# A change to a kernel

A Trainium2 kernel in raw Bass. Each change is traced through the code before it is run; then its result is given, and at the end why.

## The inputs

From the reference program:

~~~python
D_MODEL = 1024
BATCH = 1
SEQ = 512
DEPTH = 1
GRID_W = 64
CTX_LEN = 256
F_GROUPS = 4
F_GROUP_DIM = 128
F_WIDTH = F_GROUPS * F_GROUP_DIM
DN_HEADS = 8
DN_HEAD_DIM = 128
DN_WIDTH = DN_HEADS * DN_HEAD_DIM
DN_CHUNK = 64
SHORT_CONV = 5
N_DIR = 2
N_BRANCH = 2
COL_A = 0
COL_B = COL_A + N_DIR * DN_HEADS
COL_K = COL_B + N_DIR * DN_HEADS
COL_V = COL_K + DN_WIDTH
COL_Q = COL_V + DN_WIDTH
COL_Z = COL_Q + DN_WIDTH
COL_F = COL_Z + DN_WIDTH
COL_G = COL_F + F_WIDTH
IN_COLS = COL_G + N_BRANCH * D_MODEL
PEER_HEADS = 8
PEER_N_KEYS = 128
PEER_EXPERTS = PEER_N_KEYS * PEER_N_KEYS
PEER_KEY_DIM = 256
PEER_TOPK = 16
PEER_TOKEN_BLOCK = 128
N_MOD = 6
DEEPNORM_ALPHA = (2 * DEPTH) ** 0.25
DEEPNORM_BETA = (8 * DEPTH) ** -0.25
LN_EPS = 1e-6
RMS_EPS = 1e-6
L2_EPS = 1e-6
kernel_name = "hybrid_fnet_deltanet_peer_dit_layer"
_drawn_inputs = setup_inputs
def setup_inputs(seed: int = 0) -> dict:
    key = jax.random.key(seed)
    ks = jax.random.split(key, 20)
    def nrm(k, shape, s):
        return jax.random.normal(k, shape, jnp.float32) * s
    dir_shape = (DEPTH, N_DIR, DN_HEADS)
    dt = jnp.exp(jax.random.uniform(ks[9], dir_shape, jnp.float32, math.log(1e-3), math.log(1e-1)))
    return {
        'x': nrm(ks[0], (BATCH, SEQ, D_MODEL), 1.0),
        'c': nrm(ks[1], (BATCH, D_MODEL), 1.0),
        'ctx': nrm(ks[2], (BATCH, CTX_LEN, D_MODEL), 1.0),
        'c_ctx': nrm(ks[3], (D_MODEL,), 1.0),
        'w_ada': nrm(ks[4], (DEPTH, D_MODEL, N_MOD * D_MODEL), 0.5 * D_MODEL ** -0.5),
        'b_ada': nrm(ks[5], (DEPTH, N_MOD * D_MODEL), 0.02),
        'w_in': nrm(ks[6], (DEPTH, D_MODEL, IN_COLS), D_MODEL ** -0.5),
        'conv_w': nrm(ks[7], (DEPTH, SHORT_CONV, 3 * DN_WIDTH), SHORT_CONV ** -0.5),
        'a_log': jnp.log(jax.random.uniform(ks[8], dir_shape, jnp.float32, 1.0, 16.0)),
        'dt_bias': dt + jnp.log(-jnp.expm1(-dt)),
        'dn_norm_w': 1.0 + nrm(ks[10], (DEPTH, DN_HEAD_DIM), 0.02),
        'w_four': nrm(ks[11], (DEPTH, F_WIDTH, D_MODEL), F_WIDTH ** -0.5),
        'w_dn': nrm(ks[12], (DEPTH, DN_WIDTH, D_MODEL), DN_WIDTH ** -0.5),
        'w_out': nrm(ks[13], (DEPTH, D_MODEL, D_MODEL), DEEPNORM_BETA * D_MODEL ** -0.5),
        'ln_g': 1.0 + nrm(ks[14], (DEPTH, 2, D_MODEL), 0.02),
        'ln_b': nrm(ks[15], (DEPTH, 2, D_MODEL), 0.02),
        'peer_w_query': nrm(ks[16], (DEPTH, D_MODEL, PEER_HEADS * PEER_KEY_DIM), D_MODEL ** -0.5),
        'peer_sub_keys': nrm(ks[17], (DEPTH, PEER_HEADS, 2, PEER_N_KEYS, PEER_KEY_DIM // 2),
                             (PEER_KEY_DIM // 2) ** -0.5),
        'peer_u': nrm(ks[18], (DEPTH, PEER_EXPERTS, D_MODEL), D_MODEL ** -0.5),
        'peer_v': nrm(ks[19], (DEPTH, PEER_EXPERTS, D_MODEL), DEEPNORM_BETA * PEER_HEADS ** -0.5),
    }
def setup_inputs(seed=0):
    import zlib
    import numpy as np
    out = dict(_drawn_inputs(seed))
    spreads = {}
    factors = {'ctx': 8.0,
     'c_ctx': 8.0,
     'b_ada': 6.666,
     'a_log': 5.816,
     'dt_bias': 3.064,
     'dn_norm_w': 8.0}
    for name, (base, spread) in spreads.items():
        noise = np.random.default_rng([zlib.crc32(name.encode()), seed]).standard_normal(out[name].shape)
        drawn = base * np.exp(spread * noise) if base else spread * noise
        out[name] = __import__('jax').numpy.asarray(drawn.astype(out[name].dtype))
    for name, factor in factors.items():
        out[name] = (out[name] * factor).astype(out[name].dtype)
    return out
~~~

## The kernel

This version passes the check below. Parts that the changes do not touch are left out, as marked.

~~~python
import math
from contextlib import ExitStack
import numpy as np
import concourse.bass as bass
from concourse import mybir
F32 = mybir.dt.float32
F32R = mybir.dt.float32r
U32 = mybir.dt.uint32
ACT = mybir.ActivationFunctionType
ALU = mybir.AluOpType
AX = mybir.AxisListType
P = 128
D = 1024
KB = D // P
SEQ, CTX, GRID_W = 512, 256, 64
LAT = SEQ // P
# ... lines 17 to 22 left out
TAPS = 5
LEVELS = 7
HB = P // 2
FG = 4
PH, PK, TOPK = 8, 128, 16
ALPHA = 2.0 ** 0.25
LN_EPS = 1e-6
RMS_EPS = 1e-6
L2_EPS = 1e-6
FAR = -1.0e30
GTOK = 64
TK_N = 24
CD_N, CD_EXP = 56, 48
V_LOAD = 8
RADIX = SEQ // P
LINE = 512
N_IT = PK // (2 * V_LOAD) - 1
G_PARTS = 4
G_STORE = (0, 2, 4, 5)
GL_PARTS, GQ_PARTS = 2, 3
FACTOR_PARTS = GL_PARTS + GQ_PARTS
T_HEAD = 0
T_F = T_HEAD + 4 * H
T_FOUR = T_F + FG
T_MERGE = T_FOUR + 4
T_OUT = T_MERGE + 3 * KB
T_QUERY = T_OUT + 2 * KB
T_RAW = T_OUT + 4
U_Q = PH
T_U = T_QUERY + 2 * PH + U_Q
T_V = T_U + PK - U_Q
T_ALL = T_V + PK
DT = SEQ - P
U_CD = (15, 14, 14, 14)
E_LATE = 2
X_CD = U_Q
X_G = X_CD + sum(U_CD)
# ... lines 60 to 66 stand in the diff
XO_BANK = ((2, 3), *V_BANK)
def raw_slot(n):
    return n % 2 if n < T_RAW else n % RAW
def raw_loads(n):
    if n < T_RAW:
        return n // 2 + 1
    return (T_RAW // 2 if n % RAW < 2 else 0) + (n - T_RAW) // RAW + 1
RING = 4
RAW = 4
ADA_FIRST = 2 * KB
ADA_ALL = 6 * KB
ADA_W = 512
ADA_K = 2
C_ID = 0
C_U = C_ID + P
C_NEG = C_U + 2 * P
C_LVL = C_NEG + 2 * P
C_IDH = C_LVL + LEVELS * HB
C_ONE = C_IDH + P
C_IOTA = C_ONE + P
C_DFT = C_IOTA + P
C_SEL = C_DFT + 3 * P
C_ALL = C_SEL + 2
ADA_G = 4
def constants():
    c = np.zeros((P, C_ALL), np.float32)
    r = np.arange(P)
    c[:, C_ID:C_ID + P] = np.eye(P)
    j, i = r[:, None], r[None, :]
    c[:, C_U:C_U + P] = j <= i
    c[:, C_U + P:C_U + 2 * P] = j >= i
    c[:, C_NEG:C_NEG + P] = np.where(j <= i, 0.0, FAR)
    c[:, C_NEG + P:C_NEG + 2 * P] = np.where(j >= i, 0.0, FAR)
    for lv in range(LEVELS):
        s = 1 << lv
# ... lines 102 to 118 left out
def bc(ap, n):
    shape = [int(s) for s in ap.shape]
    return ap.unsqueeze(len(shape)).to_broadcast([*shape, n])
def rep(ap, n):
    shape = [int(s) for s in ap.shape]
    return ap.unsqueeze(1).to_broadcast([shape[0], n, *shape[1:]])
# ... lines 125 to 137 left out
def layer_kernel(nc, A):
    stack = ExitStack()
    with stack:
# ... lines 141 to 144 left out
        bank = [stack.enter_context(nc.psum_tensor(f"bank{i}", [P, 512], F32)) for i in range(2)]
# ... lines 146 to 158 left out
        hole_i = buf.branch()("hole_i", [KB, SEQ])
        lat_hi = buf("lat_hi", [KB, SEQ], F32R)
        hole_j = buf.branch()("hole_j", [KB, SEQ])
# ... lines 162 to 182 left out
        after = buf.branch()
# ... lines 184 to 279 left out
        e_dot = spent("e_dot", [P])
# ... lines 281 to 283 left out
        eidT = after("eidT", [3, DT])
        gu = after("gu", [4, DT])
# ... lines 286 to 305 left out
        gs = after.branch()("gs", [2, P, GTOK])
        gc_dram = nc.dram_tensor("gc_dram", (H, NU * P), F32, kind="Internal").ap()
        g_dram = nc.dram_tensor("g_dram", (DT // GTOK, P, PK, GTOK), F32, kind="Internal").ap()
        x1_dram = nc.dram_tensor("x1_dram", (LAT, P, D), F32, kind="Internal").ap()
        gu_dram = nc.dram_tensor("gu_dram", (PK, P, DT), F32, kind="Internal").ap()
        top = buf.branch()
        top.at = (nc.sbuf_usable_end - 4 * (ROWS + 1) * D) // 32 * 32
        assert max(keys.at, after.at + 4 * 2 * P * GTOK) <= top.at
        after.facing(weights)
        c_hi = after("c_hi", [4, DT], F32R)
        c_lo = after("c_lo", [4, DT], F32R)
        cf = after("cf", [2, DT])
        gl = [m("gl%d" % j, [V_LOAD, DT]) for j, m in enumerate((after, spare))]
        gq = [m("gq%d" % j, [DT // GTOK, V_LOAD, GTOK]) for j, m in enumerate((after, spare))]
# ... lines 320 to 322 left out
        rows = top("rows", [ROWS, D])
# ... lines 324 to 431 left out
        e_free = sem("e_free")
        row_id = sem("row_id")
        row_in = sems("row_in", ROWS // 2)
        row_used = sem("row_used")
# ... lines 436 to 440 left out
        oh_i_done = sem("oh_i_done")
        oh_j_done = sem("oh_j_done")
# ... lines 443 to 471 left out
        def pairs(t, lv, c0, n, p0=0, np_=P):
            s = 1 << lv
            return bass.AP(t[:, :, :, :].tensor, p0 * NDIR * NCH * HB + c0 * HB,
# ... lines 475 to 477 left out
        def per_head(t, h):
            return t[:, bass.ds(h * NU, NU)]
        def one(t, h, u):
            return t[:, bass.ds(h * NU + u, 1)]
# ... lines 482 to 490 left out
        P_KIND = (0, 0, 1, 1, 2)
# ... lines 492 to 505 left out
        def _(sp_):
# ... lines 507 to 560 left out
            with sp_.Fori(0, H - 1) as h:
# ... lines 562 to 575 left out
            with sp_.Fori(2, mid) as i:
# ... lines 577 to 581 left out
            with sp_.Fori(mid, (T_RAW - T_F) // 2) as i:
# ... lines 583 to 596 left out
            with sp_.Fori(1, (PK - U_Q) // 4 - 2) as i:
# ... lines 598 to 600 left out
            def load_gl(q, slot, part):
                n = V_LOAD // GL_PARTS
                own = slice(part * n, (part + 1) * n)
                src = gu_dram.rearrange("(q i) p t -> q p i t", i=V_LOAD)
                sp_.dma_start(gl[slot][:, own, :], src[q, :, own, :]).then_inc(v_full[slot], 16)
            def load_gq(q, slot, part):
                n = DT // GTOK // GQ_PARTS
                own = slice(part * n, (part + 1) * n)
                src = g_dram.rearrange("g j (q i) t -> q j g (i t)", i=V_LOAD)
                sp_.dma_start(gq[slot][:, own, :, :].rearrange("p g i t -> p g (i t)"),
                              src[q, :, own, :]).then_inc(v_full[slot], 16)
# ... lines 612 to 616 left out
            for j in range(2):
                sp_.wait_ge(gs_st[j], DT // GTOK // 2 * G_PARTS * 16)
# ... lines 619 to 647 left out
            with sp_.Fori(1, N_IT) as r_:
# ... lines 649 to 658 left out
        def _(act):
# ... lines 660 to 674 left out
            for k in range(KB):
# ... lines 676 to 679 left out
                nc.scalar.activation(hm[:, k % 2, CTX:], bank[k % 2][:, :], ACT.Identity, bias=mods[:, k, 0:1],
                                     scale=mods[:, KB + k, 0:1]).then_inc(hin_mod, 1)
# ... lines 682 to 698 left out
            def middle_tap(n, o):
# ... lines 700 to 704 left out
                nc.scalar.activation(cv[:, o % 2, 0:size], bank[P_BANK[o]][:, 0:size], ACT.Copy,
                                     scale=cwm[:, P_KIND[o]:P_KIND[o] + 1]).then_inc(center, 1)
# ... lines 707 to 712 left out
            def square_q(n):
                act.wait_ge(sq_sum, n)
                act.wait_ge(silu, n * 5 + 5)
                nc.scalar.activation(sqq[:, :], qT[:, :], ACT.Square, scale=math.sqrt(RMS_EPS * P)).then_inc(sq_done, 1)
# ... lines 717 to 720 left out
            def identity_x(n):
                act.wait_ge(mx_mm, n * 14)
                nc.scalar.copy(Xh[:, :, :, :].rearrange("p d c n -> p (d c) n"), rep(ident_h, NU)).then_inc(id_done, 1)
            def identity_xt(n):
                act.wait_ge(xtt_mm, n * 12)
                act.wait_ge(xt_done, n * 18)
                nc.scalar.copy(XTh[:, :, :, :].rearrange("p d c n -> p (d c) n"), rep(ident_h, NU)).then_inc(id_done, 1)
            def zero_xt():
                nc.scalar.activation(XT[:, :, :, :].rearrange("p d c n -> p (d c) n"), rep(ident, NU), ACT.Copy,
                                     scale=0.0).then_inc(id_done, 1)
# ... lines 731 to 736 left out
            def silu_z(n):
                act.wait_ge(proj, n * 6 + 6)
                nc.scalar.activation(flat3(dn[:, bass.ds(n, 1), :]), bank[P_BANK[Z_LAT]][:, :], ACT.Silu).then_inc(z_done, 1)
# ... lines 740 to 746 left out
            def values(n, chunks, src):
# ... lines 748 to 751 left out
                for i, c in enumerate(chunks):
                    nc.scalar.activation(Vt[:, c, :], src[:, i * P:(i + 1) * P], ACT.Copy,
                                         scale=invr[:, c:c + 1]).then_inc(vev, 1)
            def square_o(h):
                act.wait_ge(o_done, h + 1)
                act.wait_ge(ssqo, h)
                nc.scalar.activation(sqo_t[:, :], bank[2][:, :], ACT.Square, scale=1.0 / math.sqrt(P)).then_inc(sqo, 1)
# ... lines 759 to 839 left out
            with act.Fori(1, H - 1) as h:
# ... lines 841 to 884 left out
            with act.Fori(0, 2) as i:
                for m in range(4):
# ... lines 887 to 892 left out
                    nc.scalar.copy(mg_hi[:, bass.ds(i * 4 + m, 1), :], ma[:, 2:3, :]).then_inc(mgh, 1)
# ... lines 894 to 905 left out
            def modulate(dst, src, k):
                nc.scalar.activation(dst, src, ACT.Identity, bias=mods[:, 3 * KB + k, 0:1],
                                     scale=mods[:, 4 * KB + k, 0:1]).then_inc(hin_mod, 1)
# ... lines 909 to 929 left out
            def act_u(i, per, x):
                act.wait_ge(a_mm, i * per + (x + 1))
                act.wait_ge(gu_st[x % 4], i * (per * 4) + x // 4 * 16 + 16)
                nc.scalar.activation(gu[:, x % 4, :], bank[6 + x % 2][:, 0:DT], ACT.Gelu).then_inc(gelu, 1)
            def act_u_kept(x):
                act.wait_ge(a_mm, x + 1)
                nc.scalar.activation(gl[0][:, x - (PK - V_LOAD), :], bank[6 + x % 2][:, 0:DT],
# ... lines 937 to 939 left out
                act.wait_ge(s_mm, s + 1)
                nc.scalar.copy(sc[:, s % 2, :, :].rearrange("p a b -> p (a b)"), bank[4 + s % 2][:, :]).then_inc(s_ev, 1)
            for i in range(2):
                for j in range(PH):
                    act.wait_ge(q_mm, i * PH + (j + 1))
                    nc.scalar.copy(qq[:, j % RING, :], bank[j % 2][:, :]).then_inc(q_ev, 1)
                    if i + j:
                        keep_scores(i * PH + j - 1)
                    hi_n(T_QUERY + RING + 3 * (j // 2) + j % 2, i, 12)
                    if j % 2:
                        act_u(i, 4, j // 2)
                        hi_n(T_QUERY + RING + 3 * (j // 2) + 2, i, 12)
            keep_scores(2 * PH - 1)
            def keep_experts(b):
                act.wait_ge(e_tr, b)
                nc.scalar.copy(eidT[:, :, b * P - P:b * P],
                               bank[4][:, 0:3 * P].rearrange("p (a b) -> p a b", a=3)).then_inc(e_free, 1)
            def soft(b):
                for j in range(U_CD[b]):
                    if b > 1 and j == E_LATE:
                        keep_experts(b - 1)
                    act_u(0, 0, X_CD + sum(U_CD[:b]) + j)
                    hi_n(T_U + RING + sum(U_CD[:b]) + j)
                    if j == 8:
                        act.wait_ge(cd, b * CD_N + CD_EXP)
                        nc.scalar.activation(bf[5][:, :, :], bf[4][:, :, :], ACT.Exp).then_inc(cd_exp, 1)
            act.wait_ge(s_ev, 2 * PH)
            nc.scalar.copy(bank[5][:, 0:P], iota).then_inc(e_free, 1)
            for b in range(LAT):
                soft(b)
            keep_experts(LAT - 1)
            def store_g(i, j, part):
                n = PK // G_PARTS
                own = slice(part * n, (part + 1) * n)
# ... lines 974 to 979 stand in the diff
                    for z in range(2):
# ... lines 981 to 986 stand in the diff
                    nc.scalar.activation(gu[:, x % 4, :], bank[6 + x % 2][:, 0:DT], ACT.Gelu).then_inc(gelu, 1)
                    n = T_U + x - U_Q + RING
                    act.wait_ge(raw_full[raw_slot(n)], i * (2 * GTOK // 8 // RAW * 16) + raw_loads(n) * 16)
# ... lines 990 to 1000 stand in the diff
            def first_factors():
                own_gu = gu_dram.rearrange("(q i) p t -> q p i t", i=V_LOAD)[0]
                own_g = g_dram.rearrange("g j (q i) t -> q j g (i t)", i=V_LOAD)[0]
                for part in range(GL_PARTS):
                    n = V_LOAD // GL_PARTS
                    own = slice(part * n, (part + 1) * n)
                    act.dma_start(gl[1][:, own, :], own_gu[:, own, :]).then_inc(v_full[1], 16)
                for part in range(GQ_PARTS):
                    n = DT // GTOK // GQ_PARTS
                    own = slice(part * n, (part + 1) * n)
                    act.dma_start(gq[1][:, own, :, :].rearrange("p g i t -> p g (i t)"),
                                  own_g[:, own, :]).then_inc(v_full[1], 16)
            for x in range(X_END, PK):
                if x == PK - V_LOAD:
                    for j in range(2):
                        act.wait_ge(gs_st[j], DT // GTOK // 2 * G_PARTS * 16)
                if x == PK - 4:
                    act.dma_start(gb2[:, 0, :], A["ln"][1].partition_broadcast(P)).then_inc(ld_gb, 16)
                    act.dma_start(gb2[:, 1, :], A["ln"][3].partition_broadcast(P)).then_inc(ld_gb, 16)
                if x < PK - V_LOAD:
                    act_u(0, 0, x)
                else:
                    act_u_kept(x)
                if x == PK - 1:
                    first_factors()
                hi_n(T_U - U_Q + x + RING)
                if x - X_END < G_PARTS:
                    store_g(DT // GTOK // 2 - 1, 1, x - X_END)
                if x >= PK - 4:
                    act_c(0, x - (PK - 4))
            def act_v(i, y):
                act.wait_ge(v_mm, i * 4 + (y + 1))
                act_c(i * 4, y + 4)
                hi_n(T_V + RING + y, i, 4)
            for y in range(4):
                act_v(0, y)
                if y == 0:
                    act.wait_ge(row_used, P)
                    nc.scalar.activation(e_act[:, :], e_dot[:, :], ACT.Gelu).then_inc(dot_act, 1)
            with act.Fori(1, PK // 4 - 1) as i:
                for y in range(4):
                    act_v(i, y)
            for t in range(LAT - 1):
                act.wait_ge(ln_rstd, 2 * LAT + 1 + t + 1)
                if t == LAT - 2:
                    act.wait_ge(ln_rstd, 2 * LAT + 1 + LAT)
                    for i in range(2):
                        nc.scalar.activation(xo[:, t, i * 512:(i + 1) * 512], bank[XO_BANK[t][i]][:, :], ACT.Identity,
                                             bias=shift, scale=rstd[:, t:t + 1]).then_inc(ln_out, 1)
                    break
                for i in range(2):
                    act.wait_ge(ln_gain, 2 * LAT + 2 * t + i + 1)
                    nc.scalar.activation(xo[:, t, i * 512:(i + 1) * 512], bank[XO_BANK[t][i]][:, :], ACT.Copy,
                                         scale=rstd[:, t:t + 1]).then_inc(ln_out, 1)
        @block.gpsimd
        def _(pool):
# ... lines 1057 to 1077 left out
            def normalise(f):
# ... lines 1079 to 1082 left out
                nc.gpsimd.tensor_mul(rst[:, :, :], bc(rno[:, :], P), rep(ones, LAT)).then_inc(rst_done, 1)
# ... lines 1084 to 1087 left out
            def inverse(h, fin):
# ... lines 1089 to 1092 left out
                nc.gpsimd.tensor_mul(kS[:, :].rearrange("p (c n) -> p c n", n=P), kT[:, :].rearrange("p (c n) -> p c n", n=P),
                                     rep(ones, NCH)).then_inc(kd_done, 1)
# ... lines 1095 to 1098 left out
                for d in range(NDIR):
                    nc.gpsimd.tensor_mul(units(Kd)[:, :, d, :, :], Kn[:, :, :].rearrange("p (g c) n -> p g c n", g=NG),
                                         bc(kd_scale[:, :, d, :], P)).then_inc(kd_done, 1)
# ... lines 1102 to 1112 left out
            with pool.Fori(1, H - 1) as h:
# ... lines 1114 to 1122 left out
            with pool.Fori(1, (T_RAW - T_F) // 4 - 1) as i:
# ... lines 1124 to 1131 left out
                pool.wait_ge(hin_hi, 2 * KB + g + 1)
                nc.gpsimd.tensor_sub(lat_lo[:, 2 * g:2 * g + 2, 0:2 * P], h2[:, 2 * g:2 * g + 2, :],
                                     lat_hi[:, 2 * g:2 * g + 2, 0:2 * P].bitcast(F32)).then_inc(part_lo, 1)
            lo(0, T_QUERY - 3, 0)
            root(0, 0)
            lo(1, T_QUERY - 2, 1)
            root(1, 1)
            lo(2, T_QUERY - 1, 2)
            root(2, 0)
            lo(3, T_QUERY, 3)
            root(3, 1)
            root(4, 2)
            lo(0, T_QUERY + 1, 0)
            root(5, 2)
            for g in range(KB // 2):
                early_low(g)
                if g == 1:
                    root(6, 3)
            root(7, 3)
            lo(1, T_QUERY + 2, 1)
            def fetch(q):
                if q == 0:
                    pool.wait_ge(row_id, 1)
                if q >= ROWS and q % 2 == 0:
                    pool.wait_ge(row_used, q - ROWS + 2)
                table = A["peer_u"] if q < P else A["peer_v"]
                nc.gpsimd.indirect_dma_start(rows[:, q % ROWS, :], None, table,
                                             bass.IndirectOffsetOnAxis(ap=e_row[:, q % P:q % P + 1], axis=0)
                                             ).then_inc(row_in[q % ROWS // 2], 16)
            def tile_of(q):
                u = T_U - U_Q + RING + 2
                n = q - ROWS
                if q < ROWS:
                    return u + X_CD + U_CD[0] - 3 + q // 2
                if n < DOT_G:
                    return u + X_CD + U_CD[0] + 2 + n * U_CD[1] // DOT_CD
                if n < DOT_END:
                    return u + X_G + (n - DOT_G) * 4 // DOT_T
                if n < P:
                    return u + X_END + (n - DOT_END) * (PK - X_END) // (P - DOT_END)
                return T_V + n - P + RING + 1
            q = 0
            for n in range(T_QUERY + 2, T_ALL):
                if n < T_V + RING:
                    lo(n % RING, n + 1, raw_slot(n))
                while q < 2 * P and tile_of(q) <= n:
                    fetch(q)
                    q += 1
            for q in range(q, 2 * P):
                fetch(q)
            def last_root(t):
                pool.wait_ge(ln_var, 2 * LAT + 1 + t + 1)
                nc.gpsimd.tensor_tensor(rstd[:, t:t + 1], vare[:, t:t + 1], nhalf[:, 0:1], ALU.pow).then_inc(ln_rstd, 1)
            def last_bias(t):
                pool.wait_ge(ld_gb, 64)
                pool.wait_ge(ln_out, NCH + LAT + 2 * t + 2)
                nc.gpsimd.tensor_add(xo[:, t, :], xo[:, t, :], gb2[:, 1, :]).then_inc(ln_bias, 1)
            last_root(0)
            last_bias(0)
            last_root(1)
            last_bias(1)
            last_root(2)
            pool.wait_ge(ln_rstd, 2 * LAT + 1 + LAT - 1)
            nc.gpsimd.tensor_scalar(shift, mv[:, LAT - 2, 0:1], rstd[:, LAT - 2:LAT - 1], -1.0,
                                    ALU.mult, ALU.mult).then_inc(ln_rstd, 1)
            pool.wait_ge(ln_out, NCH + LAT + 2 * (LAT - 2) + 2)
            nc.gpsimd.tensor_mul(xo[:, LAT - 2, :], xo[:, LAT - 2, :], gb2[:, 0, :]).then_inc(ln_bias, 1)
            last_root(3)
            pool.wait_ge(ln_bias, 2 * LAT + LAT - 1)
            last_bias(2)
        @block.vector
        def _(dve):
            steps = [0]
            def link(ins):
                steps[0] += 1
# ... lines 1207 to 1223 left out
            def scales(a, b):
                return nc.vector.scalar_tensor_tensor(
                    mods[:, a:b, :], bank[7][:, 2 * a:2 * b].rearrange("p (a b) -> p a b", b=2), 1.0,
                    bc(b_ada[:, a:b], 2), ALU.add, ALU.add).then_inc(mods_done, 1)
# ... lines 1228 to 1235 left out
            nc.vector.tensor_tensor(mods[:, 0:KB, :], bank[7][:, 0:2 * KB].rearrange("p (a b) -> p a b", b=2),
                                    bc(b_ada[:, 0:KB], 2), ALU.add)
# ... lines 1238 to 1257 left out
            def over_units(t, d):
                return bc(bc(t[:, d * H:(d + 1) * H], NG), 2)
# ... lines 1260 to 1288 left out
            def conv_of(h, o):
# ... lines 1290 to 1293 left out
                def weight(t):
                    return cw[:, t, bass.ds(h + kind * H, 1)]
# ... lines 1296 to 1307 left out
            def middle_weights(n):
                dve.wait_ge(center, n * 5)
                own = cw[:, TAPS // 2, :].rearrange("p (k h) -> p k h", k=3)
                nc.vector.tensor_copy(cwm[:, :].unsqueeze(2), own[:, :, bass.ds(n, 1)]).then_inc(mid_w, 1)
# ... lines 1312 to 1324 left out
            def key_norms(n):
                dve.wait_ge(invr_done, n)
                for c in (2, 3, 4, 5, 0, 1):
                    dve.wait_ge(kk, n * 3 + (1 if c >= CT else 2))
                    nc.vector.scalar_tensor_tensor(kk_diag[:, c, :], key_product(c), 1.0, ident, ALU.mult, ALU.mult,
                                                   accum_out=rk[:, c:c + 1]).then_inc(diag_sum, 1)
# ... lines 1331 to 1346 left out
            def first_masked(n, g):
                dve.wait_ge(lt, (n + 1) * (NG + NCH))
                for z in range(2):
                    nc.vector.tensor_tensor(W[half(z), 3 * g:3 * g + 3, :], Lt[half(z), 3 * g:3 * g + 3, half(z)],
                                            rep(cst[half(z), C_LVL:C_LVL + HB], 3), ALU.mult).then_inc(mask_t, 1)
# ... lines 1352 to 1361 left out
            def attention(h, c):
# ... lines 1363 to 1365 left out
                nc.vector.scalar_tensor_tensor(att[:, g, :, half], rep(bank[1][:, c * P:(c + 1) * P], NDIR),
# ... lines 1367 to 1371 left out
            def gate_output(f):
                dve.wait_ge(z_done, f + 1)
                dve.wait_ge(sqo, f + 1)
                o_h = flat3(dn[:, bass.ds(f, 1), :])
                nc.vector.scalar_tensor_tensor(o_h, bank[2][:, :], nrm_w[:, 0:1], o_h, ALU.mult, ALU.mult).then_inc(out_done, 1)
            def scale_output(f):
                dve.wait_ge(rbc_mm, f + 1)
                dve.wait_ge(out_done, f * 2 + 1)
                o_h = flat3(dn[:, bass.ds(f, 1), :])
                nc.vector.tensor_tensor(o_h, o_h, bank[1][:, :], ALU.mult).then_inc(out_done, 1)
            def modulation(h):
                dve.wait_ge(row_tr, h + 3)
                nc.vector.tensor_tensor(mods[:, bass.ds(h * 4 + ADA_FIRST, 4), :],
                                        bank[6][:, 0:8].rearrange("p (a b) -> p a b", b=2),
                                        bc(b_ada[:, bass.ds(h * 4 + ADA_FIRST, 4)], 2), ALU.add).then_inc(mods_done, 1)
            def inverse(h, fin):
# ... lines 1388 to 1390 left out
                for lv in range(1, LEVELS):
                    level_mask = rep(cst[:, C_LVL + lv * HB:C_LVL + (lv + 1) * HB], 3)
# ... lines 1393 to 1548 left out
            with dve.Fori(1, H - 1) as h:
# ... lines 1550 to 1575 left out
            for i in range(2):
                nc.vector.tensor_tensor(diag[i].rearrange("p (b n) -> p b n", n=P), rep(ident, KB),
                                        bc(mods[:, (2 + 3 * i) * KB:(3 + 3 * i) * KB, 0], P), ALU.mult).then_inc(diag_done, 1)
            dve.wait_ge(f_ev, 3 * FG + KB)
            with dve.Fori(0, 2) as i:
                for m in range(4):
                    dve.wait_ge(sig, i * 8 + (2 * m + 1))
                    nc.vector.tensor_tensor(ma[:, 0, :], sg[:, 0, :], fourT[:, bass.ds(i * 4 + m, 1), :].rearrange("p o n -> p (o n)"),
# ... lines 1584 to 1591 left out
                    nc.vector.tensor_tensor(mg_lo[:, bass.ds(i * 4 + m, 1), :], ma[:, 2:3, :],
                                            mg_hi[:, bass.ds(i * 4 + m, 1), :].bitcast(F32), ALU.subtract).then_inc(mgl, 1)
# ... lines 1594 to 1683 left out
            gain_and_bias(3, n3)
            n3 = second_moments(3)
            low_rows(2)
            normalised(3, n3)
            low_rows(3)
            def turn(count):
                nc.vector.tensor_copy(mark[:, :], ones[:, 0:1]).then_inc(count, 1)
            def top16(src, cut, vals, ids, n, wait, count):
                turn(count)
                for i in range(n):
                    nc.vector.max(vals[i][:, 0:8], src[i]).then_inc(count, 1)
                wait(n + 1)
                turn(count)
                for i in range(n):
                    nc.vector.max_index(ids[i][:, 0:8], vals[i][:, 0:8], src[i]).then_inc(count, 1)
                    nc.vector.match_replace(cut[i], vals[i][:, 0:8], src[i], -3.0e38).then_inc(count, 1)
                wait(3 * n + 2)
                turn(count)
                for i in range(n):
                    nc.vector.max(vals[i][:, 8:16], cut[i]).then_inc(count, 1)
                wait(4 * n + 3)
                turn(count)
                for i in range(n):
                    nc.vector.max_index(ids[i][:, 8:16], vals[i][:, 8:16], cut[i]).then_inc(count, 1)
            with dve.Fori(0, 2 * PH // 4) as it:
                for j in range(4):
                    dve.wait_ge(s_ev, it * 4 + (j + 1))
                    dve.wait_ge(tk_out, it * 8 + 2 * j)
                    top16([sc[:, j % 2, b, :] for b in range(LAT)], [sc2[:, b, :] for b in range(LAT)],
                          [t16[:, j, b, :] for b in range(LAT)], [i16[:, j, b, :] for b in range(LAT)], LAT,
                          lambda n: dve.wait_ge(tk, it * (4 * TK_N) + (TK_N * j + n)), tk)
                    dve.wait_ge(tk, it * (4 * TK_N) + (TK_N * j + TK_N))
                    o = bass.ds(it * 4 + j, 1)
                    nc.vector.tensor_copy(topv[:, o, :, :], t16[:, j:j + 1, :, :]).then_inc(tk_out, 1)
                    nc.vector.tensor_copy(topi[:, o, :, :], i16[:, j:j + 1, :, :]).then_inc(tk_out, 1)
            dve.wait_ge(tk_out, 4 * PH)
            def dot(i, q):
                if q % 2 == 0:
                    dve.wait_ge(row_in[q % ROWS // 2], i * (4 * DOT_T * 4) + (q // ROWS + 1) * 32)
                row = rows[:, q % ROWS, :]
                nc.vector.scalar_tensor_tensor(row, row, 1.0, pair[:, :], ALU.mult, ALU.mult,
                                               accum_out=e_dot[:, bass.ds(i * (4 * DOT_T) + q, 1)]).then_inc(row_used, 1)
            def candidates(b):
                def block_dots(part):
                    if b:
                        first, last = part * DOT_CD // 4, (part + 1) * DOT_CD // 4
                        if b == 1 and part < 2:
                            first, last = (0, 0) if part == 0 else (0, last)
                        for m in range(first, last):
                            dot(0, (b - 1) * DOT_CD + m)
                made = [0]
                def step(ins):
                    made[0] += 1
                    ins.then_inc(cd, 1)
                def synced():
                    dve.wait_ge(cd, b * CD_N + made[0])
                def side(t, s_):
                    v = t[:, :, b:b + 1, :].rearrange("p (h s) o k -> p s h (o k)", s=2)
                    return v[:, s_]
                step(nc.vector.tensor_tensor(cand[:, :, :].rearrange("p h (a c) -> p h a c", a=TOPK),
                                             bc(side(topv, 0), TOPK),
                                             side(topv, 1).unsqueeze(2).to_broadcast([P, PH, TOPK, TOPK]), ALU.add))
                synced()
                block_dots(0)
                base = made[0]
                top16([cand[:, h, :] for h in range(PH)], [cand2[:, h, :] for h in range(PH)],
                      [bs[:, h, :] for h in range(PH)], [bj[:, h, :] for h in range(PH)], PH,
                      lambda n: dve.wait_ge(cd, b * CD_N + (base + n)), cd)
                made[0] += 5 * PH + 4
                synced()
                step(nc.vector.tensor_scalar(bja[:, :, :], bj[:, :, :], 4, None, ALU.logical_shift_right))
                step(nc.vector.tensor_scalar(bjc[:, :, :], bj[:, :, :], 15, None, ALU.bitwise_and))
                step(nc.vector.tensor_tensor(bf[4][:, :, :], bs[:, :, :], bc(bs[:, :, 0], TOPK), ALU.subtract))
                assert made[0] == CD_EXP
                block_dots(1)
                synced()
                step(nc.vector.tensor_copy(bf[0][:, :, :], bja[:, :, :]))
                step(nc.vector.tensor_copy(bf[1][:, :, :], bjc[:, :, :]))
                synced()
                for s_ in range(2):
                    io = iota[:, 0:TOPK].unsqueeze(1).to_broadcast([P, PH * TOPK, TOPK])
                    step(nc.vector.tensor_tensor(hot[s_][:, :, :, :].rearrange("p h k a -> p (h k) a"),
                                                 bc(bf[s_][:, :, :].rearrange("p h k -> p (h k)"), TOPK), io, ALU.is_equal))
                for s_ in range(2):
                    block_dots(2 + s_)
                    synced()
                    step(nc.vector.tensor_tensor(pick[:, :, :, :], hot[s_][:, :, :, :],
                                                 side(topi, s_).unsqueeze(2).to_broadcast([P, PH, TOPK, TOPK]), ALU.mult))
                    synced()
                    if b > 1 and s_ == 0:
                        dve.wait_ge(e_tr, b - 1)
                    nc.vector.tensor_reduce(eidx[:, s_, :].rearrange("p (h k) -> p h k", h=PH), pick[:, :, :, :],
                                            AX.X, ALU.add).then_inc(cd_out, 1)
                    dve.wait_ge(cd_out, b * 3 + (s_ + 1))
                dve.wait_ge(cd_exp, b + 1)
                step(nc.vector.tensor_reduce(bf[6][:, :, 0], bf[5][:, :, :], AX.X, ALU.add))
                synced()
                step(nc.vector.reciprocal(bf[7][:, :, 0], bf[6][:, :, 0]))
                synced()
                weight = e_gate[:, :] if b == 0 else eidx[:, 2, :]
                nc.vector.tensor_tensor(weight.rearrange("p (h k) -> p h k", h=PH), bf[5][:, :, :],
                                        bc(bf[7][:, :, 0], TOPK), ALU.mult).then_inc(cd_out, 1)
                assert made[0] == CD_N
                if b == 0:
                    nc.vector.scalar_tensor_tensor(e_row[:, :], eidx[:, 0, :], float(PK), eidx[:, 1, :], ALU.mult,
                                                   ALU.add).then_inc(row_id, 1)
            for b in range(LAT):
                candidates(b)
            def marks(i, g):
# ... lines 1793 to 1804 stand in the diff
                        dve.wait_ge(g_mm, i * 32 + (g - 1))
                    marks(i, g)
                    for m in range(DOT_T * g // 8, DOT_T * (g + 1) // 8):
                        dot(i, DOT_G + m)
            dve.wait_ge(e_free, 2)
            token_block(0, True)
            dve.wait_ge(e_free, LAT)
            with dve.Fori(1, DT // P) as i:
                token_block(i, False)
            for q in range(DOT_END, P - 4):
                dot(0, q)
            def coefficients(i, x, first=False):
                slot = x // V_LOAD
                if x % V_LOAD == 0:
                    kept = 0 if slot else GL_PARTS
                    dve.wait_ge(v_full[slot], i * (16 * FACTOR_PARTS) + 16 * (FACTOR_PARTS - kept))
                if first and slot == 0:
                    dve.wait_ge(gelu, PK - V_LOAD + x + 1)
                nc.vector.tensor_tensor(cf[:, x % 2, :].rearrange("p (g t) -> p g t", t=GTOK),
                                        gl[slot][:, x % V_LOAD, :].rearrange("p (g t) -> p g t", t=GTOK),
                                        gq[slot][:, :, x % V_LOAD, :], ALU.mult).then_inc(cf_done, 1)
            def low_parts(i, x):
                dve.wait_ge(ch, i * 16 + (x + 1))
                nc.vector.tensor_sub(c_lo[:, x % 4, :], cf[:, x % 2, :],
                                     c_hi[:, x % 4, :].bitcast(F32)).then_inc(cl, 1)
                dve.wait_ge(cl, i * 16 + (x + 1))
            def low_weights(i, x):
                n = T_V + x
                if x == RING:
                    dve.wait_ge(split_done, i * 16 + n)
                dve.wait_ge(hi_done, i * 16 + (n + 1))
                nc.vector.tensor_sub(w_lo[:, n % RING, :], raw_at(raw_slot(n)),
                                     w_hi[:, n % RING, :].bitcast(F32)).then_inc(split_done, 1)
            def add_row(i, x, first):
                if x % 2 == 0:
                    dve.wait_ge(row_in[x % ROWS // 2], i * 64 + (P // ROWS + x // ROWS + 1) * 32)
                dve.wait_ge(row_used, i * 16 + (P + x))
                weight = e_coef[:, bass.ds(i * 16 + x, 1)]
                if first:
                    nc.vector.tensor_scalar(pair[:, :], rows[:, x % ROWS, :], weight, None, ALU.mult).then_inc(row_used, 1)
                else:
                    nc.vector.scalar_tensor_tensor(pair[:, :], rows[:, x % ROWS, :], weight, pair[:, :], ALU.mult,
                                                   ALU.add).then_inc(row_used, 1)
            for x in range(2):
                coefficients(0, x, True)
            for x in range(4):
# ... lines 1851 to 1867 left out
            with dve.Fori(1, N_IT) as i:
# ... lines 1869 to 1873 left out
            def gated(t, cols):
                for i in cols:
                    xo_bank = bank[XO_BANK[t][i]][:, :]
                    nc.vector.tensor_tensor(xo_bank, xo_bank, g2row[:, i * 512:(i + 1) * 512], ALU.mult).then_inc(xo_gate, 1)
            def with_input(t, cols):
                dve.wait_ge(raw_full[t], raw_loads(T_ALL + t) * 16)
                for i in cols:
# ... lines 1881 to 1884 left out
            def half_sums(t, cols):
                for i in cols:
# ... lines 1887 to 1899 left out
            for x in range(16):
# ... lines 1901 to 1907 left out
                if x == 12:
                    dve.wait_ge(row_used, 2 * P)
# ... lines 1910 to 1941 left out
        def _(pe):
            mm, transpose = nc.tensor.matmul, nc.tensor.transpose
            def ada_part(tile, out, j):
                for i in range(ADA_K):
                    k = ADA_K * j + i
                    own = out[k % ADA_G * 32:k % ADA_G * 32 + 32, :]
                    last = mm(own, cond_s[:, k, :], tile[:, i * ADA_W:(i + 1) * ADA_W], start=k < ADA_G,
# ... lines 1949 to 1970 left out
            def gate_block(k):
                for xh, xl, out, lo_at in ((lat_hi, lat_lo, bank[4][0:32, :], low_in(k)),
                                           (ctx_hi, ctx_lo, bank[5][0:32, 0:CTX], low_in(k) + 1)):
                    pe.wait_ge(hin_lo, lo_at)
                    last = mm3(out, ab_hi[:, k, :], ab_lo[:, k, :], xh[:, k, :], xl[:, k, :], k == 0, k == KB - 1)
                    if k == KB - 1:
                        last.then_inc(gate_mm, 1)
# ... lines 1978 to 1998 left out
            for k in range(4, KB):
                gate_block(k - 4)
                turn_in(k)
            for k in range(4, KB):
                gate_block(k)
# ... lines 2004 to 2396 left out
            def scores_u(x, slot):
                for k in range(KB):
                    last = mm3(bank[6 + x % 2][:, 0:DT], *w_block(slot, k), lat_hi[:, k, P:], lat_lo[:, k, P:],
# ... lines 2400 to 2410 left out
            pe.wait_ge(part_lo, FG + H + KB // 2)
            for i in range(2):
                for j in range(PH):
                    n = 3 * (j // 2) + j % 2
                    pe.wait_ge(split_done, i * 12 + (T_QUERY + n + 1))
                    pe.wait_ge(q_ev, i * PH + max(j - 1, 0))
                    if i + j == 0:
                        last = first_query()
                    else:
                        for k in range(KB):
                            last = mm3(bank[j % 2][:, :], *w_block(n % RING, k), lat_hi[:, k, :], lat_lo[:, k, :],
                                       k == 0, k == KB - 1)
                    last.then_inc(q_mm, 1)
                    if i + j:
                        score_set(i * PH + j - 1)
                    if j % 2:
                        pe.wait_ge(split_done, i * 12 + (T_QUERY + n + 2))
                        pe.wait_ge(gelu, i * 4 + max(j // 2 - 1, 0))
                        scores_u(j // 2, (n + 1) % RING)
            score_set(2 * PH - 1)
            def turned_experts(b):
                pe.wait_ge(cd_out, b * 3 + 3)
                pe.wait_ge(e_free, b)
                for r_ in range(3):
                    last = transpose(bank[4][:, r_ * P:(r_ + 1) * P], eidx[:, r_, :], ident)
                last.then_inc(e_tr, 1)
            for j in range(U_CD[0]):
                pe_u(0, X_CD + j)
            for b in range(1, LAT):
                for j in range(U_CD[b]):
                    if b > 1 and j == E_LATE:
                        turned_experts(b - 1)
                    if b == LAT - 1 and j == U_CD[b] - 1:
                        turned_experts(b)
                    pe_u(0, X_CD + sum(U_CD[:b]) + j)
# ... lines 2446 to 2453 stand in the diff
                            last = mm(bank[z][:, v * P:(v + 1) * P], hole_j[:, 4 * z + v, 0:P], hole_i[:, 4 * z + v, 0:P],
                                      start=True, stop=True)
                        last.then_inc(g_mm, 1)
                    pe_u(i * 4, X_G + w)
            for x in range(X_END, PK):
                pe_u(0, x)
            def values_of(t, y, start, stop, cols=range(2)):
                own = slice(t * P, (t + 1) * P)
                parts = ((c_hi, w_hi), (c_hi, w_lo), (c_lo, w_hi))
                for n, (c_, w_) in enumerate(parts):
                    for e in cols:
                        last = mm(bank[V_BANK[t][e]][:, :], c_[:, y % 4, own], w_[:, y % RING, e * 512:(e + 1) * 512],
                                  start=start and n == 0, stop=stop and n == 2)
                return last
            def pe_v(i, y, start):
                pe.wait_ge(split_done, i + (T_V + y + 1))
                pe.wait_ge(cl, i + (y + 1))
                for t in range(DT // P):
                    if t == DT // P - 1 and start:
                        pe.wait_ge(gelu, PK)
                    last = values_of(t, y, start, False)
                last.then_inc(v_mm, 1)
            pe.wait_ge(g_ev, DT // 4)
            for y in range(4):
                pe_v(0, y, y == 0)
            with pe.Fori(1, PK // 4 - 1) as i:
                for y in range(4):
                    pe_v(i * 4, y, False)
            for t in range(DT // P - 1):
                for y in range(PK - 4, PK):
                    if t == 0:
                        pe.wait_ge(split_done, T_V + y + 1)
                        pe.wait_ge(cl, y + 1)
                    last = values_of(t, y, False, y == PK - 1)
                last.then_inc(v_fin, 1)
            for e in range(2):
                for y in range(PK - 4, PK):
                    last = values_of(DT // P - 1, y, False, y == PK - 1, [e])
# ... lines 2492 to 2547 left out
~~~

## The check

Each version is built for the chip and then run in the instruction-level simulator with its race detector on. The run must end, and the outputs must be finite and agree with the reference within bounds. A version can fail by a data race, a semaphore race, a deadlock, NaN or inf, wrong values, a read of memory that it has not written, or a refusal by the build. The simulator fills memory that was never written with NaN and refuses most reads of bytes that still belong to an earlier tile.

## Change 1, to the kernel above

~~~diff
--- before.py
+++ after.py
@@ -60,7 +60,7 @@
 X_END = X_G + DT // 8
 ROWS = 8
 DOT_CD = 11
-DOT_T = 6
+DOT_T = 7
 DOT_G = (LAT - 1) * DOT_CD
 DOT_END = DOT_G + DOT_T * (DT // 32)
 V_BANK = ((0, 1), (4, 5), (6, 7))
@@ -974,6 +974,12 @@
                 if part == 0:
                     act.wait_ge(g_ev, i * (2 * GTOK // 4) + (j + 1) * (GTOK // 4))
                 act.dma_start(g_dram[i * 2 + j, :, own, :], gs[:, j, own, :]).then_inc(gs_st[j], 16)
+            def gate_marks(g):
+                act.wait_ge(oh_i_done, 2 * g + 1)
+                for v in range(4):
+                    mark_ = hole_j[:, 4 * (g % 2) + v, 0:P]
+                    last = nc.scalar.activation(mark_, mark_, ACT.Copy, scale=eidT[:, 2, 4 * g + v:4 * g + v + 1])
+                last.then_inc(oh_j_done, 1)
             def gate_block(i, j, first):
                 act.wait_ge(gs_st[j], i * (16 * G_PARTS))
                 for w in range(GTOK // 8):
@@ -981,6 +987,9 @@
                         act.wait_ge(g_mm, i * (2 * GTOK // 4) + (j * GTOK // 4 + 2 * w + z + 1))
                         nc.scalar.copy(gs[:, j, :, 8 * w + 4 * z:8 * w + 4 * z + 4],
                                        bank[z][:, :].rearrange("p (t i) -> p i t", t=4)).then_inc(g_ev, 1)
+                    for g in range(2 * (8 * (2 * i + j) + w + 1), 2 * (8 * (2 * i + j) + w + 2)):
+                        if g < DT // 4:
+                            gate_marks(g)
                     x = X_G + j * (GTOK // 8) + w
                     act.wait_ge(a_mm, i * (2 * GTOK // 8) + (x + 1))
                     act.wait_ge(gu_st[x % 4], i * (4 * GTOK // 4 // 2) * 2 + x // 4 * 16 + 16)
@@ -990,11 +999,12 @@
                     nc.scalar.copy(w_hi[:, n % RING, :], raw_at(raw_slot(n))).then_inc(hi_done, 1)
                     if w in G_STORE and not (first and j == 0):
                         store_g(i if j else i - 1, 1 - j, G_STORE.index(w))
-            for j in range(2):
-                gate_block(0, j, True)
-            with act.Fori(1, DT // GTOK // 2) as i:
+            act.wait_ge(e_free, LAT)
+            for g in range(2):
+                gate_marks(g)
+            for i in range(DT // GTOK // 2):
                 for j in range(2):
-                    gate_block(i, j, False)
+                    gate_block(i, j, i == 0)
             def act_c(i, y):
                 act.wait_ge(cf_done, i + (y + 1))
                 nc.scalar.copy(c_hi[:, y % 4, :], cf[:, y % 2, :]).then_inc(ch, 1)
@@ -1793,12 +1803,9 @@
                 z = g % 2
                 own = slice(4 * z, 4 * z + 4)
                 cols = bass.ds(i * 128 + 4 * g, 4)
-                nc.vector.tensor_tensor(hole_i[:, own, 0:P], rep(bank[5][:, 0:P], 4), bc(eidT[:, 0, cols], P),
-                                        ALU.is_equal).then_inc(oh_i_done, 1)
-                for v in range(4):
-                    col = bass.ds(i * 128 + (4 * g + v), 1)
-                    nc.vector.tensor_scalar(hole_j[:, 4 * z + v, 0:P], bank[5][:, 0:P], eidT[:, 1, col], eidT[:, 2, col],
-                                            ALU.is_equal, ALU.mult).then_inc(oh_j_done, 1)
+                for hole, half_ in ((hole_j, 1), (hole_i, 0)):
+                    nc.vector.tensor_tensor(hole[:, own, 0:P], rep(bank[5][:, 0:P], 4), bc(eidT[:, half_, cols], P),
+                                            ALU.is_equal).then_inc(oh_i_done, 1)
             def token_block(i, first):
                 for g in range(32):
                     if g >= 2 or not first:
@@ -2446,8 +2453,8 @@
             with pe.Fori(0, DT // 32) as i:
                 for w in range(4):
                     for z in range(2):
-                        pe.wait_ge(oh_i_done, i * 8 + (2 * w + z + 1))
-                        pe.wait_ge(oh_j_done, i * 32 + (8 * w + 4 * z + 4))
+                        pe.wait_ge(oh_i_done, i * 16 + 2 * (2 * w + z + 1))
+                        pe.wait_ge(oh_j_done, i * 8 + (2 * w + z + 1))
                         if z == 0:
                             pe.wait_ge(g_ev, i * 8 + 2 * w)
                         for v in range(4):
~~~

### Trace

1. The diff, hunk by hunk.
 - `DOT_T` 6 to 7. This alters `DOT_END`, `tile_of`, the dots per group in `token_block`, and the strides `4 * DOT_T` and `4 * DOT_T * 4` in `dot`. It touches `rows`, `row_in`, `row_used` and `e_dot`.
 - New `gate_marks(g)` on ACT. It scales four `hole_j` slices in place by `eidT[:, 2, ...]` and touches `oh_i_done` and `oh_j_done`.
 - `gate_block` calls `gate_marks` for the next two groups before the Gelu and the `w_hi` copy.
 - The ACT loop is unrolled, with a wait on `e_free` and groups 0 and 1 ahead of it.
 - DVE `marks` becomes two `tensor_tensor` compares, `hole_j` then `hole_i`, both on `oh_i_done`.
 - PE waits become `i * 16 + 2 * (...)` and `i * 8 + (...)`.

2. Are the mark counts right? Group g (0 to 95) adds 2 to `oh_i_done`, `hole_j` first, so `2 * g + 1` means `hole_j` of g is written. PE at i=0, w=0, z=0 waits 2 and 1. At i=6, w=1, z=1 the group is 51 and the waits are 96+8=104 and 52. At i=11, w=3, z=1 they are 192 and 96. `oh_j_done` now rises once per group, on the last of four activations. The Trainium skill gives ScalarE a strict FIFO queue, so the last one covers the three before it. The counts close.

3. Who reuses `hole_j`? DVE before group g waits `g_mm` of g-1, so PE has finished group g-2, and PE had waited on `oh_j_done` for that group. ACT's writes are therefore ordered before DVE's rewrite. ACT's read of DVE's compare is ordered by `2 * g + 1`. Closed by `pe.wait_ge(oh_j_done, i * 8 + (2 * w + z + 1))`.

4. Is `eidT[:, 2, ...]` valid on ACT? `keep_experts(1..3)` write it. `e_free` is 1 from the iota copy plus 3, so `act.wait_ge(e_free, LAT)` covers all of them. A `[P, 1]` scale in SBUF is legal for an activation. The compare's PSUM input `bank[5]` is the only PSUM tensor in the DVE instruction, and its output is in SBUF. Closed.

5. Does the last trip of the unrolled loop overrun? At i=2, j=1, w=7 the range is 96 to 97, and `if g < DT // 4` skips it. At i=0, j=0, w=0 the range is 2, 3. The groups run 0 to 95 once each. Closed.

6. Row counts with `DOT_T = 7`: `DOT_G` = 33, `DOT_END` = 33 + 84 = 117. Each token block does 28 dots, three blocks do 84, and `range(117, 124)` follows. The totals agree.

7. Do the slots agree in the runtime loop? `row = rows[:, q % ROWS, :]` uses the static q. The real row is `i * 28 + q`, as the `e_dot` column shows. Formerly the stride was 24, a multiple of 8. Now 28 % 8 = 4. Block i=0 takes rows 33 to 60 in the right slots. Block i=1 starts with real row 61, which `fetch` puts in slot 61 % 8 = 5, but the code reads `rows[:, 1, :]` since 33 % 8 = 1. At i=2 the offset is 56, so the slots agree again. All 28 dots of block 1 use a slot four off.

8. What is in slot 1 at `dot(1, 33)`? Row 57, already overwritten with its product by the in-place output, or row 65. `fetch(64)` waits `row_used` >= 64 - 8 + 2 = 58, and `fetch(65)` has no wait of its own. Before `dot(1, 33)` the count is 61, since that dot is the 62nd. The wait for 58 covers row 57's dot but not this access. q = 33 is odd, so DVE takes no wait on `row_in` here either; its last wait on `row_in[0]` was for row 56.

9. Does another path order them? `tile_of(65)`: n = 57, (57 - 33) * 4 // 7 = 13, so with B = T_U - U_Q + RING + X_G the tile is B + 15. Pool's loop calls `lo` for tile B + 15 before that fetch. The lines of `lo` are left out; its argument `n + 1` matches the `hi_done` count in `low_weights`. ACT copies tile B + 15 at i=0, j=1, w=7, after `gate_marks(32)` and `gate_marks(33)`. The latter waits `oh_i_done` >= 67, raised by DVE's `marks` for group 33, and `dot(1, 33)` comes after those marks (local g=1: `range(0, 1)`). So this path orders the marks before the fetch, not the dot. PE's path through `g_mm` also starts at the marks. The indirect DMA writing slot 1 and the DVE read and write of slot 1 are not ordered in either direction.

10. What of the waits that follow? `dot(1, 34)` waits `row_in[1]` >= 112 + 5 * 32 = 272. Rows 58 and 59 bring it to 256. The next 16 comes from row 66 or row 67, both adding to the same semaphore, so the threshold names neither transfer surely. The Trainium skill's DMA page warns that two DMAs in flight on one semaphore can fill each other's count.

11. Can 272 be reached at all? `tile_of(66)`: n = 58, 25 * 4 // 7 = 14, so tile B + 16. Pool runs `lo` for B + 16 before the fetch, and by the reading of step 9 that needs ACT's copy of tile B + 16. ACT makes that copy at i=1, j=0, w=0, after `gate_marks(34)` and `gate_marks(35)`. Group 35 is local g=3 of block 1, which DVE reaches only after local g=2, whose `range(1, 2)` holds `dot(1, 34)`. The cycle is DVE on row 66, Pool on ACT's copy, ACT on DVE's marks. This is a likely hang after the slot fault, resting partly on the unprinted body of `lo`.

12. Was there a cycle in block 0? At ACT step w, marks 2w+3 need the dots of g up to 2w+2. At w=6, 7 * 15 // 8 = 13, so rows through 45, and the even-row wait needs row 45 as well. `tile_of(45)` is (37 - 33) * 4 // 7 = 2, giving B + 4, already copied. At w=14, dots reach local 26 and row 59; (59 - 8 - 33) * 4 // 7 = 10, giving B + 12, also copied. Block 0 proceeds, so execution reaches block 1.

13. Does the race come before the hang? `dot(1, 33)` at local g=1 precedes `dot(1, 34)` at g=2, and `fetch(65)` hangs on tile B + 15, one tile before the stuck one. Both conflicting accesses can execute before the cycle closes. They are unordered on every schedule, even where the dot happens to finish first.

14. Weighing: the new ACT marks are counted and ordered correctly. The change of `DOT_T` breaks the ring, because 28 is not a multiple of `ROWS`. Met first is the unordered pair on `rows` slot 1, `dot(1, 33)` against the gather of row 65. Next come the ambiguous `row_in[1]` threshold and the probable cycle through row 66, and wrong dot products if the run ever ended. The forecast is a data race, with a hang as the nearest alternative.

Verdict before the run: it fails with a data race (chance of passing: 2 in 100).

### Result

The version failed with a data race.

~~~text
RaceCondition: Single-core race (core 0)
WRITE(rows_204) without proper synchronization with prior op WRITE(rows_204) which is DVE instruction #2087, but this WRITE is only synchronized with DVE instructions through #2085. The current op is SDMA packets on SWDGE queue 0 (qPoolDynamic) engines 0,1,2,3,4,5,6,7,8,9,10,11,12,13,14,15 (#65 on engine 0).
Prior Instruction I-7461 : DVE TensorScalarPtr out=[dt.float32@rows_204_set+1024:[[8192, 128], [1, 1024]], dt.float32@e_dot_164_set:R[DVE_tmp_7459][[128, 128], [1, 1]]] in=[dt.float32@rows_204_set+1024:[[8192, 128], [1, 1024]], 1, dt.float32@pair_set:[[1024, 128], [1, 1024]]] op0=AluOpType.mult reverse0=False op1=AluOpType.mult reverse1=False apply_transpose=False is_tensor_scalar_addr=False is_scalar_tensor_tensor=True is_tensor_tensor_scan=False negate_second_output=False  update:S[row_used]++1
Current Instruction I-4161 :  PL DMACopy out=[dt.float32@rows_204_set+1024:[[8192, 128], [1, 1024]]] in=[dt.float32@peer_u_set:[[1024, 16384], [1, 1024]], dt.uint32@e_row_162_set+65:[[128, 128], [1, 1]], R[Pool_last_index_4159]] queue=qPoolDynamic mode=Copy oob_is_err=True cce_op=AluOpType.bypass single_packet=False ant_dge_precooked=False  update:S[row_in0]+=16
~~~

## Trying a fix

Step 7 found this fault. In the message, `rows_204_set+1024` is slot 1, the prior DVE #2087 is a dot, and the gather with `e_row+65` is row 65. That gather is synchronized only through DVE #2085. The repair needs the absolute row number in `dot`, for slot, wait and column, with static block numbers because `28 % ROWS` is 4.

~~~diff
--- before.py
+++ after.py
@@ -1729,9 +1729,10 @@
             dve.wait_ge(tk_out, 4 * PH)
             def dot(i, q):
+                q += i * (4 * DOT_T)
                 if q % 2 == 0:
-                    dve.wait_ge(row_in[q % ROWS // 2], i * (4 * DOT_T * 4) + (q // ROWS + 1) * 32)
+                    dve.wait_ge(row_in[q % ROWS // 2], (q // ROWS + 1) * 32)
                 row = rows[:, q % ROWS, :]
                 nc.vector.scalar_tensor_tensor(row, row, 1.0, pair[:, :], ALU.mult, ALU.mult,
-                                               accum_out=e_dot[:, bass.ds(i * (4 * DOT_T) + q, 1)]).then_inc(row_used, 1)
+                                               accum_out=e_dot[:, bass.ds(q, 1)]).then_inc(row_used, 1)
             def candidates(b):
                 def block_dots(part):
@@ -1817,5 +1818,5 @@
             token_block(0, True)
             dve.wait_ge(e_free, LAT)
-            with dve.Fori(1, DT // P) as i:
+            for i in range(1, DT // P):
                 token_block(i, False)
             for q in range(DOT_END, P - 4):
~~~

Row 61 now uses slot 5, and the wait of row 64 for 58 dots covers both rows that its pair replaces. At ACT step W the marks need rows whose gathers sit at tile B + W - 2 or earlier, so the likely cycle of step 11 goes as well. The counts still end at 124 before the last four dots. The remaining risk lies in left-out lines: calls of `dot`, the body of `lo`, and code after block 0 that no run has reached. Chance of passing: 85 in 100.

The patched version passed the check.

The run confirms the absolute row number in `dot` with static blocks; no chip ran it. It cures the fault and keeps seven dots per eight groups and the scaling on ACT, giving up DVE's runtime loop. "tile B + W - 2 or earlier" fails at W = 2: row 38 waits for row 39, gathered at B + 1, still already copied. "code after block 0 that no run has reached" is false: `dot(1, 33)` had run.

## Why change 1 failed

A ring slot's previous access must be ordered before the gather that rewrites it; the code's ring and the checker's message both give this rule. With `DOT_T = 6` a block's stride was 24, a multiple of `ROWS`, and that protected the static slot. A chip would be harmed: the code sends block 1's dots to slots holding other rows, whatever the timing.

The trace in hindsight. The cause was reached exactly. Step 7 decided it, and steps 8 and 9 named the pair and the reach of the indirect order.

Steps 9 and 11 rested on the left-out body of `lo`; the first result agrees with step 9. The cycle of step 11 and the shared count of 272 in step 10 were not run to a verdict, since the checker stopped first. The patched version has neither in that form: real row 62 waits `row_in[3]` >= 256, which is met only by all sixteen gathers on that semaphore through row 63.

To carry over. When a count per loop trip changes in a loop with a runtime index, check that the trip's total is still a multiple of every ring whose slot or semaphore is chosen from the static part of the index.
